# A change to a kernel

A Trainium2 kernel in raw Bass. Each change is traced through the code before it is run; then its result is given, and at the end why.

## The inputs

From the reference program:

~~~python
D_MODEL = 1024
BATCH = 1
SEQ = 512
DEPTH = 2
HEAD_DIM = 64
N_HEADS_A = 8
N_HEADS_B = 8
WIDTH_A = N_HEADS_A * HEAD_DIM
WIDTH_B = N_HEADS_B * HEAD_DIM
DILATED_CONFIGS = ((128, 1), (512, 4), (2048, 16))
SEG = 128
Q_BLOCK = 128
RET_HEADS = 4
RET_QK_DIM = D_MODEL // RET_HEADS
RET_V_DIM = 2 * D_MODEL // RET_HEADS
RET_CHUNK = 128
MLP_HIDDEN = 4 * D_MODEL
RMS_EPS = 1e-6
GN_EPS = 1e-6
EVEN_IN = 3 * WIDTH_A + 3 * WIDTH_B + N_HEADS_B
ODD_IN = 6 * D_MODEL
N_EVEN = (DEPTH + 1) // 2
N_ODD = DEPTH // 2
kernel_name = "hybrid_dilated_fox_retention_trunk"
_drawn_inputs = setup_inputs
def setup_inputs(seed: int = 0) -> dict:
    key = jax.random.key(seed)
    ks = jax.random.split(key, 12)
    f32 = jnp.float32
    out_scale = (2.0 * DEPTH) ** -0.5
    def dense(k, shape, fan_in, scale=1.0):
        return jax.random.normal(k, shape, f32) * (scale * fan_in ** -0.5)
    return {
        "x": jax.random.normal(ks[0], (BATCH, SEQ, D_MODEL), f32),
        "norm_mix_g": 1.0 + 0.02 * jax.random.normal(ks[1], (DEPTH, D_MODEL), f32),
        "norm_ffn_g": 1.0 + 0.02 * jax.random.normal(ks[2], (DEPTH, D_MODEL), f32),
        "even_w_in": dense(ks[3], (N_EVEN, D_MODEL, EVEN_IN), D_MODEL),
        "even_b_f": 2.0 + 0.5 * jax.random.normal(ks[4], (N_EVEN, N_HEADS_B), f32),
        "even_w_out": dense(ks[5], (N_EVEN, WIDTH_A + WIDTH_B, D_MODEL), WIDTH_A + WIDTH_B, out_scale),
        "odd_w_in": dense(ks[6], (N_ODD, D_MODEL, ODD_IN), D_MODEL),
        "odd_w_out": dense(ks[7], (N_ODD, 2 * D_MODEL, D_MODEL), 2 * D_MODEL, out_scale),
        "ffn_w_in": dense(ks[8], (DEPTH, D_MODEL, MLP_HIDDEN), D_MODEL),
        "ffn_w_out": dense(ks[9], (DEPTH, MLP_HIDDEN, D_MODEL), MLP_HIDDEN, out_scale),
        "final_g": 1.0 + 0.02 * jax.random.normal(ks[10], (D_MODEL,), f32),
    }
def setup_inputs(seed=0):
    import zlib
    import numpy as np
    out = dict(_drawn_inputs(seed))
    spreads = {}
    factors = {'norm_mix_g': 3.677, 'norm_ffn_g': 3.289, 'final_g': 2.927}
    for name, (base, spread) in spreads.items():
        noise = np.random.default_rng([zlib.crc32(name.encode()), seed]).standard_normal(out[name].shape)
        drawn = base * np.exp(spread * noise) if base else spread * noise
        out[name] = jnp.asarray(drawn.astype(out[name].dtype))
    for name, factor in factors.items():
        out[name] = (out[name] * factor).astype(out[name].dtype)
    return out
~~~

## The kernel

This version passes the check below. Parts that the changes do not touch are left out, as marked.

~~~python
from contextlib import ExitStack
import numpy as np
import concourse.bass as bass
from concourse import mybir
F32 = mybir.dt.float32
F32R = mybir.dt.float32r
BF16 = mybir.dt.bfloat16
ALU = mybir.AluOpType
ACT = mybir.ActivationFunctionType
P = 128
S = 512
D = 1024
TT = S // P
KT = D // P
HD = 64
WA = 512
NPAIR = 8
NHEAD = 16
NFOX = 8
RH = 4
RV = 512
HID = 4096
CHUNKS = HID // D
EPS = 1e-6
PASSES = ((0, 0), (0, 1), (1, 0))
NEG = -1e30
BIG = 3.0e38
PAN_E, PAN_M0, PAN_O, PAN_M1, PANELS = 0, 8, 24, 40, 56
JOB_E, JOB_M0, JOB_O, JOB_M1 = 0, 33, 97, 177
AEV_M0, AEV_O, AEV_M1 = 24, 56, 104
DEV_M0, DEV_O, DEV_M1 = 9, 41, 73
DEV_END = 105
E_PANELS = [("v", 0), ("qk", 0), ("qk", 1), ("qk", 2), ("v", 1), ("qk", 3), ("out", 0), ("out", 1)]
GATE_JOB = 4
def e_first_job(n):
    return 4 * n + (1 if n >= 1 else 0)
def e_job_of(pair, which):
    panel = {0: 1, 1: 2, 2: 3, 3: 5}[pair // 2]
    return e_first_job(panel) + 2 * (pair % 2) + which
def e_aev(job):
    return job + 1 if job < GATE_JOB else job
STEP_AFTER = {7: [0], 8: [1], 9: [2], 10: [3], 11: [4], 12: [5], 13: [6], 14: [7], 15: [None],
              19: [8], 21: [9], 22: [10], 23: [11], 24: [12, 13, 14, 15, None]}
UNITS = ((3,), (2, 0), (1,))
ORDER = (3, 2, 0, 1)
OFF = {3: 0, 2: 512, 0: 896, 1: 1024}
# ... lines 47 to 58 left out
TURN_AFTER_JOB = {16: 3, 24: 7}
def trunk(nc, x_in, norm_mix_g, norm_ffn_g, even_w_in, even_b_f, even_w_out, odd_w_in, odd_w_out,
# ... lines 61 to 69 left out
    with ExitStack() as ctx:
        def sb(name, shape, dt=F32):
            return ctx.enter_context(nc.sbuf_tensor(name, shape, dt))
        def sem(name):
            return ctx.enter_context(nc.semaphore(name))
        slots = [[sb(f"w_{part}{s}", [P, 8, 512], F32R) for part in ("hi", "lo")] for s in range(2)]
        raw = sb("raw", [P, 4, 2, 512])
        x = sb("x", [P, TT, D])
        hT = [sb(f"hT_{part}", [P, KT, S], F32R) for part in ("hi", "lo")]
# ... lines 79 to 81 left out
        ident = sb("ident", [P, P])
# ... lines 83 to 86 left out
        bias_f = sb("bias_f", [NFOX, 1])
# ... lines 88 to 103 left out
        delta = arena[:, 8960:9472]
        lncount = arena[:, 9472:9984]
# ... lines 106 to 108 left out
        causal = table[:, 0, 0:P]
        xn = arena[:, 4096:6144].rearrange("p (s n) -> p s n", s=2)
        junk = arena[:, 6656:7680]
        relu_sb = arena[:, 0:1024].rearrange("p (s n) -> p s n", s=2)
# ... lines 113 to 118 left out
        ATT_OFF = (0, 512, 896, 1152)
# ... lines 120 to 122 left out
        bank = [ctx.enter_context(nc.psum_tensor(f"bank{i}", [P, 512], F32)) for i in range(8)]
        raw_landed = [sem(f"raw_landed{c}") for c in range(4)]
        hi_split = sem("hi_split")
        lo_split = sem("lo_split")
        job_done = sem("job_done")
        aev = sem("aev")
        dev = sem("dev")
        x_landed = [sem(f"x_landed{t}") for t in range(TT)]
        const_landed = sem("const_landed")
        wf_landed = sem("wf_landed")
        gain_landed = sem("gain_landed")
        decay_landed = sem("decay_landed")
        consts_made = sem("consts_made")
# ... lines 136 to 141 left out
        xn_ready = sem("xn_ready")
        xnT_done = sem("xnT_done")
        hT_hi = sem("hT_hi")
        hT_lo = sem("hT_lo")
# ... lines 146 to 183 left out
        block = ctx.enter_context(nc.Block())
        @block.sync
        def _(sp):
            for t in range(TT):
                sp.dma_start(x[:, t, :], x_tiles[t]).then_inc(x_landed[t], 16)
            def quarter(n, c, srcs):
                if not (isinstance(n, int) and n == 0):
                    sp.wait_ge(lo_split, 4 * n + c - 3)
                for e, src in enumerate(srcs):
                    dst = raw[:, c, e, :]
                    if len(src.shape) == 3:
                        dst = dst.rearrange("p (w n) -> p w n", w=2)
                    sp.dma_start(dst, src).then_inc(raw_landed[c], 16)
            def plain(w, r0, c0):
                return [w[bass.ds(r0 + P * k, P), bass.ds(c0, 512)] for k in range(KT)]
            def query_key(w, c0, width):
                return [w[P * k:P * k + P, bass.ds(c0, 2 * width)].rearrange("p (w n) -> p w n", w=2)[:, :, 0:256]
                        for k in range(KT)]
            def panel(n, srcs):
                for c in range(4):
                    quarter(n, c, srcs[2 * c:2 * c + 2])
            def e_panel(n):
                kind, i = E_PANELS[n]
                if kind == "v":
                    return plain(w_even, 0, 3 * WA * i + 2 * WA)
                if kind == "qk":
                    return query_key(w_even, 3 * WA * (i // 2) + 256 * (i % 2), WA)
                return plain(w_eout, 0, 512 * i)
            panel(0, e_panel(0))
            for ap, src in ((ident, c_ident), (causal, c_causal), (delta, c_delta), (lncount, c_lncount),
                            (bias_f[:, :], even_b_f.rearrange("a f -> f a"))):
                with nc.allow_non_contiguous_dma(reason="eight biases, one a partition"):
                    sp.dma_start(ap if ap is not ident else ident[:, :], src).then_inc(const_landed, 16)
            sp.dma_start(wf[:, :, :], w_even[:, 6 * WA:6 * WA + NFOX].rearrange("(k p) n -> p k n", p=P)
                         ).then_inc(wf_landed, 16)
            for n in range(1, PAN_M0):
                panel(n, e_panel(n))
            def mlp(layer, base, c):
                w1, w2 = ffn_w_in[layer], ffn_w_out[layer]
                for e in range(2):
                    panel(base + 4 * c + e, plain(w1, 0, 1024 * c + 512 * e))
                for e in range(2):
                    panel(base + 4 * c + 2 + e, plain(w2, 1024 * c, 512 * e))
            with sp.Fori(0, CHUNKS) as c:
                mlp(0, PAN_M0, c)
            def head_qk(h):
                v = w_odd[:, 0:2 * D].rearrange("r (w n) -> r w n", w=2)
                return [v[P * k:P * k + P, :, bass.ds(256 * h, 256)] for k in range(KT)]
            def head_out(h):
                return [w_oout[bass.ds(512 * h + P * c, P), 512 * f:512 * f + 512] for c in range(4) for f in range(2)]
# ... lines 234 to 250 left out
        def _(pe):
            def job(parity, stat, mov, slot_waits, kts=KT, first=None):
                for k in range(kts):
                    slot_waits(k)
                    for n, (a, b) in enumerate(PASSES):
                        mm = pe.matmul(bank[parity][:, :] if first is None else bank[parity][0:first, :],
                                       stat(k, a), mov(k, b),
                                       start=(k == 0 and n == 0), stop=(k == kts - 1 and n == 2))
                mm.then_inc(job_done, 1)
            def nowait(k):
                pass
            def quarter_wait(n):
                def w(k):
                    if k % 2 == 0:
                        pe.wait_ge(lo_split, 4 * n + k // 2 + 1)
                return w
            def turn_xn(norm):
                for t in range(TT):
                    pe.wait_ge(xn_ready, 4 * norm + t + 1)
                    for b in range(2):
                        if t == 3:
                            pe.wait_ge(hT_lo, 8 * norm + b + 1)
                        dst = bank[2 + 2 * (t % 3) + b]
                        for k in range(4):
                            mm = pe.transpose(dst[:, P * k:P * k + P], xn[:, t % 2, P * (4 * b + k):P * (4 * b + k) + P],
                                              ident[:, :])
                        mm.then_inc(xnT_done, 1)
                pe.wait_ge(hT_lo, 8 * (norm + 1))
            pe.wait_ge(const_landed, 16 * 5)
            turn_xn(0)
            def scores_unit(h, u):
                q = 3 * h + u
                ready = ((4 * h - 1), 4 * h, 4 * h + 1)[u]
                if ready > 0:
                    pe.wait_ge(logit_ready, ready)
                if u == 0:
                    pair = h // 2
                    pe.wait_ge(aev, e_aev(e_job_of(pair, 1)))
                dst = bank[2 + q % 2]
                col = 0
                rows = slice(HD * (h % 2), HD * (h % 2) + HD)
                st = (h // 2) % 2
                fox = h >= 8
                for tb in UNITS[u]:
                    n = P * (tb + 1)
                    mm = pe.matmul(dst[:, col:col + n], qk_sb[rows, st, 0, P * tb:P * tb + P],
                                   qk_sb[rows, st, 1, 0:n], start=True, stop=not fox)
                    if fox:
                        mm = pe.matmul(dst[:, col + n - P:col + n], ident_bf[:, :], causal_bf[:, :],
                                       start=False, stop=True)
                    col += n
                mm.then_inc(score_done, 1)
            def turn_prob(h, u):
                q = 3 * h + u
# ... lines 305 to 332 left out
            def turn_output(pair):
                pe.wait_ge(o_norm, pair + 1)
                if pair:
                    pe.wait_ge(oT_lo, pair)
                for t in range(TT):
                    mm = pe.transpose(bank[7][:, P * t:P * t + P], o_sb[:, P * t:P * t + P], ident[:, :])
                mm.then_inc(oT_done, 1)
            def attention(j):
                for h, g, pair in attention_steps(j):
                    if pair is not None:
                        turn_output(pair)
                    for u in range(3):
                        if h is not None:
                            scores_unit(h, u)
                        if g is not None:
                            turn_prob(g, u)
                    if g is not None:
                        gather_values(g)
                if j in TURN_AFTER_JOB:
                    turn_output(TURN_AFTER_JOB[j])
            def e_job_free(j):
                if j < 2:
                    return
                p = j - 2
                if p == GATE_JOB:
                    pe.wait_ge(dev, 1)
                elif p < 25:
                    pe.wait_ge(aev, e_aev(p))
                else:
                    pe.wait_ge(dev, 1 + p - 24)
            pe.wait_ge(consts_made, 2)
            for n, (kind, i) in enumerate(E_PANELS):
                w = slots[n % 2]
                for q in range(4):
                    j = e_first_job(n) + q
                    e_job_free(j)
                    waits = quarter_wait(n) if q == 0 else nowait
                    if kind == "v":
                        job(j % 2, lambda k, a: hT[a][:, k, P * q:P * q + P], lambda k, b: w[b][:, k, :], waits)
                    elif kind == "qk":
                        c = 256 * (q % 2) + P * (q // 2)
                        job(j % 2, lambda k, a: w[a][:, k, c:c + P], lambda k, b: hT[b][:, k, :], waits)
                    else:
                        def both(k, waits=waits, j=j):
                            waits(k)
                            if j == e_first_job(6):
                                pe.wait_ge(oT_lo, k + 1)
                        job(j % 2, lambda k, a: oT[a][:, k, P * q:P * q + P], lambda k, b: w[b][:, k, :], both)
                    attention(j)
                if n == 0:
                    e_job_free(GATE_JOB)
                    pe.wait_ge(wf_lo, 1)
                    job(GATE_JOB % 2, lambda k, a: wf_split[a][:, k, :], lambda k, b: hT[b][:, k, :], nowait,
                        first=NFOX)
            def mlp(c, pan, jobs, avs, dvs):
                for j in range(8):
                    w = slots[j // 4]
                    if j < 2:
                        pe.wait_ge(dev, dvs + 8 * c - 1 + j)
                    else:
                        pe.wait_ge(aev, avs + 8 * c + j - 1)
                    waits = quarter_wait(pan + 4 * c + j // 4) if j % 4 == 0 else nowait
                    col = P * (j % 4)
                    job((jobs + j) % 2, lambda k, a: w[a][:, k, col:col + P], lambda k, b: hT[b][:, k, :], waits)
                for q in range(8):
                    w = slots[q // 4]
                    if q < 2:
                        pe.wait_ge(aev, avs + 8 * c + 7 + q)
                    else:
                        pe.wait_ge(dev, dvs + 8 * c + q - 1)
                    waits = quarter_wait(pan + 4 * c + 2 + q // 4) if q % 4 == 0 else nowait
                    def both(k, waits=waits, q=q):
                        waits(k)
                        if q == 0:
                            pe.wait_ge(hid_lo, (avs_hid[jobs]) + 8 * c + k + 1)
                    t = q % 4
                    job((jobs + q) % 2, lambda k, a: hid[a][:, k, P * t:P * t + P], lambda k, b: w[b][:, k, :], both)
            avs_hid = {JOB_M0: 0, JOB_M1: 32}
            turn_xn(1)
            with pe.Fori(0, CHUNKS) as c:
                mlp(c, PAN_M0, JOB_M0, AEV_M0, DEV_M0)
            turn_xn(2)
            def r_free(h, stage, q):
                if stage == "qk":
                    if q < 2:
                        pe.wait_ge(aev, AEV_O + 12 * h - 1 + q)
                    else:
                        pe.wait_ge(aev, AEV_O + 12 * h + q - 1)
                elif stage == "out":
                    if q < 2:
                        pe.wait_ge(aev, AEV_O + 12 * h + q + (-1 if isinstance(h, int) else 3))
                    else:
                        pe.wait_ge(dev, DEV_O + 8 * (h - 1) + q - 1)
                elif stage == "v":
                    if q < 2 and not (isinstance(h, int) and h == 0):
                        pe.wait_ge(dev, DEV_O + 8 * (h - 1) + 7 + q)
                    else:
                        pe.wait_ge(aev, AEV_O + 12 * h + 3 + q)
                else:
                    pe.wait_ge(aev, AEV_O + 12 * h + 7 + q)
            def r_qk(h, n, s):
                w = slots[s]
                for q in range(4):
                    r_free(h, "qk", q)
                    job((JOB_O + q) % 2, lambda k, a: w[a][:, k, P * q:P * q + P], lambda k, b: hT[b][:, k, :],
                        quarter_wait(n) if q == 0 else nowait)
            def r_vg(h, n, s, stage):
                w = slots[s]
                for q in range(4):
                    r_free(h, stage, q)
                    job((JOB_O + q) % 2, lambda k, a: hT[a][:, k, P * q:P * q + P], lambda k, b: w[b][:, k, :],
                        quarter_wait(n) if q == 0 else nowait)
            def r_scores(h):
                for s in range(4):
                    if s == 0:
                        pe.wait_ge(aev, AEV_O + 12 * h + 4)
                    if s >= 2:
                        pe.wait_ge(att_ready, 4 * h + s - 1)
                    n = S - P * s
                    for w in range(2):
                        mm = pe.matmul(bank[2 + s % 2][:, 0:n], rk_sb[:, w, P * s:P * s + P],
                                       rq_sb[:, w, P * s:S], start=(w == 0), stop=(w == 1))
                    mm.then_inc(rs_done, 1)
            def r_values(h):
                pe.wait_ge(aev, AEV_O + 12 * h + 8)
                for t in range(4):
                    pe.wait_ge(att_ready, 4 * h + t + 1)
                    for s in range(t + 1):
                        o = ATT_OFF[s] + P * (t - s)
                        mm = pe.matmul(bank[4 + t][:, :], att[:, o:o + P], v_sb[:, s, :],
                                       start=(s == 0), stop=(s == t))
                    mm.then_inc(ro_done, 1)
            def r_turn(h):
                for k in range(4):
                    if k >= 2:
                        pe.wait_ge(yT_lo, 4 * h + k - 1)
                    for t in range(4):
                        if k == 0:
                            pe.wait_ge(y_ready, 4 * h + t + 1)
                        mm = pe.transpose(bank[2 + k % 2][:, P * t:P * t + P], y_sb[:, t, P * k:P * k + P], ident[:, :])
                    mm.then_inc(yT_done, 1)
            def r_out(h, n, s, at):
                w = [slots[s][b][:, :, :].rearrange("p (k f) n -> p k (f n)", f=2) for b in range(2)]
                for q in range(8):
                    r_free(at, "out", q)
                    f, t = q // 4, q % 4
                    def waits(k, q=q):
                        if q == 0:
                            pe.wait_ge(lo_split, 4 * n + k + 1)
                            pe.wait_ge(yT_lo, 4 * h + k + 1)
                    job((JOB_O + q) % 2, lambda k, a: yT[a][:, k, P * t:P * t + P],
                        lambda k, b: w[b][:, k, 512 * f:512 * f + 512], waits, kts=4)
            r_qk(0, PAN_O, 0)
            r_vg(0, PAN_O + 1, 1, "v")
            r_scores(0)
            r_vg(0, PAN_O + 2, 0, "g")
# ... lines 489 to 496 left out
                r_values(h)
            r_turn(RH - 1)
            r_out(RH - 1, PAN_O + 15, 1, RH)
            turn_xn(3)
            with pe.Fori(0, CHUNKS) as c:
                mlp(c, PAN_M1, JOB_M1, AEV_M1, DEV_M1)
        @block.scalar
        def _(act):
            def split(n, c, slot, first_job=None):
                if first_job is not None:
                    act.wait_ge(job_done, first_job)
                act.wait_ge(raw_landed[c], 32 * n + 32)
                nc.scalar.activation(slots[slot][0][:, 2 * c:2 * c + 2, :], raw[:, c], ACT.Copy).then_inc(hi_split, 1)
            def square_sum(norm, t):
                if norm == 0:
                    act.wait_ge(x_landed[t], 16)
                else:
                    act.wait_ge(dev, (DEV_M0, DEV_O, DEV_M1, DEV_END)[norm - 1] - 3 + t)
                if norm >= 1 or t >= 1:
                    act.wait_ge(ss_ready, 4 * norm + t)
                nc.scalar.activation(junk, x[:, t, :], ACT.Square, accum_out=ssum[:, t:t + 1]).then_inc(ss_ready, 1)
            def hT_parts(norm, t):
                for b in range(2):
                    act.wait_ge(xnT_done, 8 * norm + 2 * t + b + 1)
                    nc.scalar.activation(hT[0][:, 4 * b:4 * b + 4, P * t:P * t + P],
                                         bank[2 + 2 * (t % 3) + b][:, :].rearrange("p (k n) -> p k n", k=4),
                                         ACT.Copy).then_inc(hT_hi, 1)
            def norm_tiles(norm):
                for t in range(TT):
                    square_sum(norm, t)
                    if t >= 1 and norm < 4:
                        hT_parts(norm, t - 1)
                if norm < 4:
                    hT_parts(norm, TT - 1)
            for t in range(TT):
                square_sum(0, t)
                if t >= 1:
                    hT_parts(0, t - 1)
                split(0, t, 0)
            hT_parts(0, TT - 1)
            act.wait_ge(wf_landed, 16)
            nc.scalar.activation(wf_split[0][:, :, :], wf[:, :, :], ACT.Copy).then_inc(wf_hi, 1)
            def exps(h, tbs):
                for tb in tbs:
                    c = ORDER.index(tb)
                    act.wait_ge(logit_ready, 4 * h + c + 1)
                    n = P * (tb + 1)
                    v = prob[:, h % 2, OFF[tb]:OFF[tb] + n]
                    pair, k = h // 2, 2 * tb + h % 2
                    nc.scalar.activation(v, v, ACT.Exp, bias=negmax[:, h % 2, c:c + 1], scale=-1.0,
                                         accum_out=den[:, pair % 2, k:k + 1]).then_inc(prob_ready, 1)
            def attention(j):
                for h, g, pair in attention_steps(j):
                    if pair is not None:
                        output_hi(pair)
                    if h is not None:
                        exps(h, (3, 2, 0))
                    if g is not None:
                        act.wait_ge(ptT_done, 3 * g + 3)
                        nc.scalar.activation(probT[:, OFF[1]:OFF[1] + 256], bank[4 + (3 * g + 2) % 2][:, 0:256],
                                             ACT.Copy).then_inc(pt_c, 1)
                    if h is not None:
                        exps(h, (1,))
                if j in TURN_AFTER_JOB:
                    output_hi(TURN_AFTER_JOB[j])
            def output_hi(pair):
                act.wait_ge(oT_done, pair + 1)
                nc.scalar.activation(oT[0][:, pair, :], bank[7][:, :], ACT.Copy).then_inc(oT_hi, 1)
            for n, (kind, i) in enumerate(E_PANELS):
                for q in range(4):
# ... lines 567 to 576 left out
                    if kind == "qk":
                        pair, which = 2 * i + q // 2, q % 2
                        act.wait_ge(job_done, j + 1)
                        if pair >= 2:
                            act.wait_ge(score_done, 6 * (pair - 1))
                        nc.scalar.activation(qk_sb[:, pair % 2, which, :], bank[j % 2][:, :], ACT.Copy,
                                             scale=HD ** -0.5 if which == 0 else 1.0).then_inc(aev, 1)
                    if not late:
                        attention(j)
                if n == 0:
                    act.wait_ge(gate_abs, 1)
                    nc.scalar.activation(gate[:, 2, :], gate[:, 1, :], ACT.Exp, scale=-1.0).then_inc(gate_exp, 1)
                    act.wait_ge(gate_exp, 1)
                    nc.scalar.activation(gate[:, 1, :], gate[:, 2, :], ACT.Ln, bias=1.0).then_inc(gate_ln, 1)
            def mlp(c, pan, jobs, hids, last=False):
                for j in range(8):
                    n = 4 * c + j // 4
                    split(pan + n + 1, j % 4, (j // 4 + 1) % 2, jobs + 16 * c + j if j % 4 == 0 else None)
                    act.wait_ge(job_done, jobs + 16 * c + j + 1)
                    nc.scalar.activation(relu_sb[:, j % 2, :], bank[(jobs + j) % 2][:, :], ACT.Relu).then_inc(aev, 1)
                    act.wait_ge(sq_ready, hids + 8 * c + j + 1)
                    nc.scalar.activation(hid[0][:, j, :], sq_sb[:, j % 2, :], ACT.Copy).then_inc(hid_hi, 1)
                for q in range(8):
                    if not (last and q >= 4):
                        n = 4 * c + 2 + q // 4
                        split(pan + n + 1, q % 4, (q // 4 + 1) % 2, jobs + 16 * c + 8 + q if q % 4 == 0 else None)
            norm_tiles(1)
            with act.Fori(0, CHUNKS) as c:
                mlp(c, PAN_M0, JOB_M0, 0)
            norm_tiles(2)
            def r_evac(h, n, s, stage, jobs):
                for q in range(4):
                    split(n + 1, q, 1 - s, jobs if q == 0 else None)
                    act.wait_ge(job_done, jobs + q + 1)
                    src = bank[(JOB_O + q) % 2][:, :]
                    if stage == "qk":
                        dst = (rq_sb if q < 2 else rk_sb)[:, q % 2, :]
                    else:
                        dst = (v_sb if stage == "v" else y_sb)[:, q, :]
                    nc.scalar.activation(dst, src, ACT.Silu if stage == "g" else ACT.Copy).then_inc(aev, 1)
            def r_scale(h):
                for t in range(4):
                    act.wait_ge(gn_r, 4 * h + t + 1)
                    act.wait_ge(y_part, 4 * h + t + 1)
                    nc.scalar.activation(y_sb[:, t, :], y_sb[:, t, :], ACT.Copy,
                                         scale=gn_rstd[:, t:t + 1]).then_inc(y_ready, 1)
            def r_turn(h):
                for k in range(4):
                    act.wait_ge(yT_done, 4 * h + k + 1)
                    nc.scalar.activation(yT[0][:, k, :], bank[2 + k % 2][:, :], ACT.Copy).then_inc(yT_hi, 1)
            def r_out_split(n, s, jobs):
                for c in range(4):
                    split(n + 1, c, 1 - s, jobs if c == 0 else None)
# ... lines 630 to 641 left out
            r_turn(RH - 1)
            r_out_split(PAN_O + 15, 1, JOB_O + 72)
            norm_tiles(3)
            with act.Fori(0, CHUNKS - 1) as c:
                mlp(c, PAN_M1, JOB_M1, 32)
            mlp(CHUNKS - 1, PAN_M1, JOB_M1, 32, last=True)
            norm_tiles(4)
        @block.vector
        def _(dve):
            def split(n, c, slot):
                dve.wait_ge(hi_split, 4 * n + c + 1)
                nc.vector.tensor_tensor(slots[slot][1][:, 2 * c:2 * c + 2, :], raw[:, c],
                                        slots[slot][0][:, 2 * c:2 * c + 2, :].bitcast(F32),
                                        ALU.subtract).then_inc(lo_split, 1)
            def variance(norm, t):
                dve.wait_ge(ss_ready, 4 * norm + t + 1)
                nc.vector.tensor_scalar(var[:, t:t + 1], ssum[:, t:t + 1], 1.0 / D, EPS, ALU.mult,
                                        ALU.add).then_inc(var_ready, 1)
            def normed(norm, t):
                if t == 0:
                    dve.wait_ge(gain_landed, 16 * (norm + 1))
                dve.wait_ge(rstd_ready, 4 * norm + t + 1)
                if norm < 4 and t >= 2:
                    dve.wait_ge(xnT_done, 8 * norm + 2 * (t - 2) + 2)
                if norm == 4 and t >= 2:
                    dve.wait_ge(out_saved[t % 2], 16)
                nc.vector.scalar_tensor_tensor(out=xn[:, t % 2, :], in0=x[:, t, :], scalar=rstd[:, t:t + 1],
                                               in1=gain[:, :], op0=ALU.mult, op1=ALU.mult).then_inc(xn_ready, 1)
            def hT_parts(norm, t):
                for b in range(2):
                    dve.wait_ge(hT_hi, 8 * norm + 2 * t + b + 1)
                    hi = hT[0][:, 4 * b:4 * b + 4, P * t:P * t + P].bitcast(F32)
                    nc.vector.tensor_tensor(hT[1][:, 4 * b:4 * b + 4, P * t:P * t + P],
                                            bank[2 + 2 * (t % 3) + b][:, :].rearrange("p (k n) -> p k n", k=4),
                                            hi, ALU.subtract).then_inc(hT_lo, 1)
            def residual(parity, f, t, jobs_done):
                dve.wait_ge(job_done, jobs_done)
                v = x[:, t, 512 * f:512 * f + 512]
                nc.vector.tensor_tensor(v, bank[parity][:, :], v, ALU.add).then_inc(dev, 1)
            def norm_tiles(norm, last_residual=None):
                for t in range(TT):
                    if last_residual is not None:
                        last_residual(t)
                    variance(norm, t)
                    normed(norm, t)
                    if t >= 1 and norm < 4:
                        hT_parts(norm, t - 1)
                if norm < 4:
                    hT_parts(norm, TT - 1)
            for t in range(TT):
                variance(0, t)
                normed(0, t)
                if t >= 1:
                    hT_parts(0, t - 1)
                split(0, t, 0)
            hT_parts(0, TT - 1)
            dve.wait_ge(const_landed, 16 * 5)
            nc.vector.tensor_copy(ident_bf[:, :], ident[:, :]).then_inc(consts_made, 1)
            nc.vector.tensor_copy(causal_bf[:, :], causal).then_inc(consts_made, 1)
            dve.wait_ge(wf_hi, 1)
            nc.vector.tensor_tensor(wf_split[1][:, :, :], wf[:, :, :], wf_split[0][:, :, :].bitcast(F32),
# ... lines 703 to 724 left out
            def copy_probT(g, u):
                dve.wait_ge(ptT_done, 3 * g + u + 1)
                o = OFF[UNITS[u][0]]
                nc.vector.tensor_copy(probT[:, o:o + 512], bank[4 + (3 * g + u) % 2][:, :]).then_inc(pt_ab, 1)
# ... lines 729 to 742 left out
            def output_lo(pair):
                dve.wait_ge(oT_hi, pair + 1)
                nc.vector.tensor_tensor(oT[1][:, pair, :], bank[7][:, :], oT[0][:, pair, :].bitcast(F32),
                                        ALU.subtract).then_inc(oT_lo, 1)
            def attention(j):
                for h, g, pair in attention_steps(j):
                    if pair is not None:
                        output_lo(pair)
                    for u in range(3):
                        if h is not None:
                            logits(h, u)
                        if g is not None and u < 2:
                            copy_probT(g, u)
                    if g is not None and g % 2 == 1:
                        normalise(g // 2)
                if j in TURN_AFTER_JOB:
                    output_lo(TURN_AFTER_JOB[j])
# ... lines 760 to 787 left out
            def mlp(c, pan, jobs, avs, hids, norm=None):
                for j in range(8):
                    split(pan + 4 * c + j // 4 + 1, j % 4, (j // 4 + 1) % 2)
                    dve.wait_ge(hid_lo, hids + 8 * c + j - 1) if (hids or j >= 2 or not isinstance(c, int)) else None
                    dve.wait_ge(aev, avs + 8 * c + j + 1)
                    nc.vector.tensor_tensor(sq_sb[:, j % 2, :], relu_sb[:, j % 2, :], relu_sb[:, j % 2, :],
                                            ALU.mult).then_inc(sq_ready, 1)
                    dve.wait_ge(hid_hi, hids + 8 * c + j + 1)
                    nc.vector.tensor_tensor(hid[1][:, j, :], sq_sb[:, j % 2, :], hid[0][:, j, :].bitcast(F32),
                                            ALU.subtract).then_inc(hid_lo, 1)
                for q in range(8):
                    if not (norm == 4 and q >= 4):
                        split(pan + 4 * c + 3 + q // 4, q % 4, (q // 4 + 1) % 2)
                    residual((jobs + q) % 2, q // 4, q % 4, jobs + 16 * c + 8 + q + 1)
                    if norm is not None and q >= 4:
                        t = q % 4
                        variance(norm, t)
                        normed(norm, t)
                        if t >= 1 and norm < 4:
                            hT_parts(norm, t - 1)
                if norm is not None and norm < 4:
                    hT_parts(norm, TT - 1)
# ... lines 810 to 813 left out
            def r_split(n, s):
                for c in range(4):
                    split(n + 1, c, 1 - s)
            def r_decay(h, table_row):
                for s in range(4):
                    n = S - P * s
                    dve.wait_ge(rs_done, 4 * h + s + 1)
                    nc.vector.tensor_tensor(att[:, ATT_OFF[s]:ATT_OFF[s] + n], bank[2 + s % 2][:, 0:n],
                                            table_row(n), ALU.mult).then_inc(att_ready, 1)
            def r_norm(h):
                def stats(t):
                    nc.vector.bn_stats(gn_stats[:, t, :], bank[4 + t][:, :]).then_inc(gn_st, 1)
                def aggregate(t):
                    nc.vector.bn_aggr(gn_mv[:, t, :], gn_stats[:, t, :]).then_inc(gn_ag, 1)
# ... lines 828 to 848 left out
            def r_turn(h):
                for k in range(4):
                    dve.wait_ge(yT_hi, 4 * h + k + 1)
                    nc.vector.tensor_tensor(yT[1][:, k, :], bank[2 + k % 2][:, :], yT[0][:, k, :].bitcast(F32),
                                            ALU.subtract).then_inc(yT_lo, 1)
            def r_out(n, s, jobs, norm=None):
                for q in range(8):
                    if q % 2 == 0:
                        split(n + 1, q // 2, 1 - s)
                    residual((JOB_O + q) % 2, q // 4, q % 4, jobs + q + 1)
                    if norm is not None and q >= 4:
                        t = q % 4
                        variance(norm, t)
                        normed(norm, t)
                        if t >= 1:
                            hT_parts(norm, t - 1)
                if norm is not None:
                    hT_parts(norm, TT - 1)
# ... lines 867 to 887 left out
        def _(pool):
            nc.gpsimd.memset(half_neg[:, :], -0.5).then_inc(half_made, 1)
            def load_gain(norm):
                if norm:
                    pool.wait_ge(xn_ready, 4 * norm)
                pool.dma_start(gain[:, :], gains[norm].to_broadcast([P, D])).then_inc(gain_landed, 16)
            def inv_std(norm):
                for t in range(TT):
                    pool.wait_ge(var_ready, 4 * norm + t + 1)
                    nc.gpsimd.tensor_tensor(rstd[:, t:t + 1], var[:, t:t + 1], half_neg[:, :],
                                            ALU.pow).then_inc(rstd_ready, 1)
            load_gain(0)
            pool.wait_ge(half_made, 1)
            inv_std(0)
            load_gain(1)
            for h in range(8):
                if h == 0:
                    pool.wait_ge(consts_made, 2)
                if h >= 2:
                    pool.wait_ge(logit_ready, 4 * (h - 1))
                nc.gpsimd.tensor_scalar(table[:, h % 2, :], delta, -(2.0 ** -(h + 1)), None,
                                        ALU.mult).then_inc(table_tmp, 1)
                pool.wait_ge(table_tmp, h + 1)
                nc.gpsimd.tensor_tensor(table[:, h % 2, :], table[:, h % 2, :], lncount, ALU.add).then_inc(table_ready, 1)
                if h == 1:
                    pool.wait_ge(negc_ready, 1)
                    pool.dma_start(negc_dram, negc).then_inc(negc_saved, 16)
            pool.wait_ge(negc_saved, 16)
            for h in range(8, 16):
                pool.wait_ge(logit_ready, 4 * (h - 1))
                pool.dma_start(table[:, h % 2, :], negc_dram[h - 8:h - 7, :].to_broadcast([P, S])
                               ).then_inc(bias_landed[h % 2], 16)
            inv_std(1)
            load_gain(2)
            pool.dma_start(decay, c_decay).then_inc(decay_landed, 16)
            inv_std(2)
            load_gain(3)
            def gn_inv_std(h):
                for t in range(4):
                    pool.wait_ge(gn_v, 4 * h + t + 1)
                    nc.gpsimd.tensor_tensor(gn_rstd[:, t:t + 1], gn_var[:, t:t + 1], half_neg[:, :],
                                            ALU.pow).then_inc(gn_r, 1)
            with pool.Fori(0, RH) as h:
                gn_inv_std(h)
            inv_std(3)
            load_gain(4)
            inv_std(4)
_INS = ["x", "norm_mix_g", "norm_ffn_g", "even_w_in", "even_b_f", "even_w_out", "odd_w_in", "odd_w_out",
# ... lines 936 to 940 left out
    causal = np.where(np.arange(P)[None, :] > p, NEG, 0.0).astype(np.float32)
    dist = p + (S - P) - j
    count = (dist >= 0) * ((dist <= 128) * 1 + (dist % 4 == 0) + (dist % 16 == 0))
    lncount = np.where(count > 0, np.log(np.maximum(count, 1)), NEG).astype(np.float32)
# ... lines 945 to 950 left out
def kernel(**inputs):
# ... lines 952 to 955 left out
    for name, a in [(n, inputs[n]) for n in _INS] + list(constants().items()):
        a = np.ascontiguousarray(a)
        arrays[f"in_{name}"] = a
        args.append(nc.dram_tensor(f"in_{name}", a.shape, mybir.dt.from_np(a.dtype), kind="ExternalInput").ap())
    args.append(nc.dram_tensor("out_0", (1, S, D), F32, kind="ExternalOutput").ap())
    negc_dram = nc.dram_tensor("negc_dram", (NFOX, S), F32, kind="Internal").ap()
# ... lines 962 to 965 left out
~~~

## The check

Each version is built for the chip and then run in the instruction-level simulator with its race detector on. The run must end, and the outputs must be finite and agree with the reference within bounds. A version can fail by a data race, a semaphore race, a deadlock, NaN or inf, wrong values, a read of memory that it has not written, or a refusal by the build. The simulator fills memory that was never written with NaN and refuses most reads of bytes that still belong to an earlier tile.

## Change 1, to the kernel above

~~~diff
--- before.py
+++ after.py
@@ -32,6 +32,8 @@
 DEV_END = 105
 E_PANELS = [("v", 0), ("qk", 0), ("qk", 1), ("qk", 2), ("v", 1), ("qk", 3), ("out", 0), ("out", 1)]
 GATE_JOB = 4
+def first_bank(jobs, q):
+    return 2 + q if q < 2 else (jobs + q) % 2
 def e_first_job(n):
     return 4 * n + (1 if n >= 1 else 0)
 def e_job_of(pair, which):
@@ -128,6 +130,7 @@
         aev = sem("aev")
         dev = sem("dev")
         x_landed = [sem(f"x_landed{t}") for t in range(TT)]
+        ident_landed = sem("ident_landed")
         const_landed = sem("const_landed")
         wf_landed = sem("wf_landed")
         gain_landed = sem("gain_landed")
@@ -184,7 +187,7 @@
         block = ctx.enter_context(nc.Block())
         @block.sync
         def _(sp):
-            for t in range(TT):
+            def load_x(t):
                 sp.dma_start(x[:, t, :], x_tiles[t]).then_inc(x_landed[t], 16)
             def quarter(n, c, srcs):
                 if not (isinstance(n, int) and n == 0):
@@ -209,11 +212,19 @@
                 if kind == "qk":
                     return query_key(w_even, 3 * WA * (i // 2) + 256 * (i % 2), WA)
                 return plain(w_eout, 0, 512 * i)
-            panel(0, e_panel(0))
-            for ap, src in ((ident, c_ident), (causal, c_causal), (delta, c_delta), (lncount, c_lncount),
-                            (bias_f[:, :], even_b_f.rearrange("a f -> f a"))):
-                with nc.allow_non_contiguous_dma(reason="eight biases, one a partition"):
-                    sp.dma_start(ap if ap is not ident else ident[:, :], src).then_inc(const_landed, 16)
+            load_x(0)
+            sp.dma_start(ident[:, :], c_ident).then_inc(ident_landed, 16)
+            first = e_panel(0)
+            quarter(0, 0, first[0:2])
+            load_x(1)
+            for c in range(1, 4):
+                quarter(0, c, first[2 * c:2 * c + 2])
+            load_x(2)
+            load_x(3)
+            with nc.allow_non_contiguous_dma(reason="eight biases, one a partition"):
+                for dst, src in ((causal, c_causal), (delta, c_delta), (lncount, c_lncount),
+                                 (bias_f[:, :], even_b_f.rearrange("a f -> f a"))):
+                    sp.dma_start(dst, src).then_inc(const_landed, 16)
             sp.dma_start(wf[:, :, :], w_even[:, 6 * WA:6 * WA + NFOX].rearrange("(k p) n -> p k n", p=P)
                          ).then_inc(wf_landed, 16)
             for n in range(1, PAN_M0):
@@ -264,20 +275,38 @@
                     if k % 2 == 0:
                         pe.wait_ge(lo_split, 4 * n + k // 2 + 1)
                 return w
-            def turn_xn(norm):
-                for t in range(TT):
-                    pe.wait_ge(xn_ready, 4 * norm + t + 1)
-                    for b in range(2):
-                        if t == 3:
-                            pe.wait_ge(hT_lo, 8 * norm + b + 1)
-                        dst = bank[2 + 2 * (t % 3) + b]
-                        for k in range(4):
-                            mm = pe.transpose(dst[:, P * k:P * k + P], xn[:, t % 2, P * (4 * b + k):P * (4 * b + k) + P],
-                                              ident[:, :])
-                        mm.then_inc(xnT_done, 1)
-                pe.wait_ge(hT_lo, 8 * (norm + 1))
-            pe.wait_ge(const_landed, 16 * 5)
-            turn_xn(0)
+            def turn_xn(norm, t):
+                pe.wait_ge(xn_ready, 4 * norm + t + 1)
+                for b in range(2):
+                    if t >= 2:
+                        pe.wait_ge(hT_lo, 8 * norm + 2 * (t - 2) + b + 1)
+                    dst = bank[4 + 2 * (t % 2) + b]
+                    for k in range(4):
+                        mm = pe.transpose(dst[:, P * k:P * k + P],
+                                          xn[:, t % 2, P * (4 * b + k):P * (4 * b + k) + P], ident[:, :])
+                    mm.then_inc(xnT_done, 1)
+            def first_panel(norm, n, slot):
+                w = slots[slot]
+                jobs, devs = {1: (JOB_M0, DEV_M0), 2: (JOB_O, DEV_O), 3: (JOB_M1, DEV_M1)}[norm]
+                turn_xn(norm, 2)
+                for half in range(2):
+                    pe.wait_ge(hT_lo, 8 * norm + 4 * half + 4)
+                    for q in range(4):
+                        if half == 0 and q == 2:
+                            turn_xn(norm, 3)
+                            pe.wait_ge(dev, devs)
+                        dst = bank[first_bank(jobs, q)]
+                        c = 256 * half
+                        for k in range(KT):
+                            if half == 0 and q == 0 and k % 2 == 0:
+                                pe.wait_ge(lo_split, 4 * n + k // 2 + 1)
+                            for i, (a, b) in enumerate(PASSES):
+                                mm = pe.matmul(dst[:, c:c + 256], w[a][:, k, P * q:P * q + P],
+                                               hT[b][:, k, c:c + 256],
+                                               start=(k == 0 and i == 0), stop=(k == KT - 1 and i == 2))
+                        if half == 1:
+                            mm.then_inc(job_done, 1)
+            pe.wait_ge(ident_landed, 16)
             def scores_unit(h, u):
                 q = 3 * h + u
                 ready = ((4 * h - 1), 4 * h, 4 * h + 1)[u]
@@ -291,6 +320,8 @@
                 rows = slice(HD * (h % 2), HD * (h % 2) + HD)
                 st = (h // 2) % 2
                 fox = h >= 8
+                if h == 8 and u == 0:
+                    pe.wait_ge(consts_made, 2)
                 for tb in UNITS[u]:
                     n = P * (tb + 1)
                     mm = pe.matmul(dst[:, col:col + n], qk_sb[rows, st, 0, P * tb:P * tb + P],
@@ -360,11 +391,14 @@
                     pe.wait_ge(aev, e_aev(p))
                 else:
                     pe.wait_ge(dev, 1 + p - 24)
-            pe.wait_ge(consts_made, 2)
             for n, (kind, i) in enumerate(E_PANELS):
                 w = slots[n % 2]
                 for q in range(4):
                     j = e_first_job(n) + q
+                    if n == 0:
+                        for t in ((0, 1), (2,), (3,), ())[q]:
+                            turn_xn(0, t)
+                        pe.wait_ge(hT_lo, 2 * (q + 1))
                     e_job_free(j)
                     waits = quarter_wait(n) if q == 0 else nowait
                     if kind == "v":
@@ -378,14 +412,18 @@
                             if j == e_first_job(6):
                                 pe.wait_ge(oT_lo, k + 1)
                         job(j % 2, lambda k, a: oT[a][:, k, P * q:P * q + P], lambda k, b: w[b][:, k, :], both)
+                        if i == 1 and q in (1, 2):
+                            turn_xn(1, q - 1)
                     attention(j)
                 if n == 0:
                     e_job_free(GATE_JOB)
                     pe.wait_ge(wf_lo, 1)
                     job(GATE_JOB % 2, lambda k, a: wf_split[a][:, k, :], lambda k, b: hT[b][:, k, :], nowait,
                         first=NFOX)
-            def mlp(c, pan, jobs, avs, dvs):
-                for j in range(8):
+            def mlp(c, pan, jobs, avs, dvs, first=None, last=None):
+                if first is not None:
+                    first_panel(first, pan, 0)
+                for j in range(0 if first is None else 4, 8):
                     w = slots[j // 4]
                     if j < 2:
                         pe.wait_ge(dev, dvs + 8 * c - 1 + j)
@@ -407,11 +445,13 @@
                             pe.wait_ge(hid_lo, (avs_hid[jobs]) + 8 * c + k + 1)
                     t = q % 4
                     job((jobs + q) % 2, lambda k, a: hid[a][:, k, P * t:P * t + P], lambda k, b: w[b][:, k, :], both)
+                    if last is not None and q in (5, 6):
+                        turn_xn(last, q - 5)
             avs_hid = {JOB_M0: 0, JOB_M1: 32}
-            turn_xn(1)
-            with pe.Fori(0, CHUNKS) as c:
+            mlp(0, PAN_M0, JOB_M0, AEV_M0, DEV_M0, first=1)
+            with pe.Fori(1, CHUNKS - 1) as c:
                 mlp(c, PAN_M0, JOB_M0, AEV_M0, DEV_M0)
-            turn_xn(2)
+            mlp(CHUNKS - 1, PAN_M0, JOB_M0, AEV_M0, DEV_M0, last=2)
             def r_free(h, stage, q):
                 if stage == "qk":
                     if q < 2:
@@ -482,7 +522,9 @@
                             pe.wait_ge(yT_lo, 4 * h + k + 1)
                     job((JOB_O + q) % 2, lambda k, a: yT[a][:, k, P * t:P * t + P],
                         lambda k, b: w[b][:, k, 512 * f:512 * f + 512], waits, kts=4)
-            r_qk(0, PAN_O, 0)
+                    if isinstance(at, int) and q in (6, 7):
+                        turn_xn(3, q - 6)
+            first_panel(2, PAN_O, 0)
             r_vg(0, PAN_O + 1, 1, "v")
             r_scores(0)
             r_vg(0, PAN_O + 2, 0, "g")
@@ -497,8 +539,8 @@
                 r_values(h)
             r_turn(RH - 1)
             r_out(RH - 1, PAN_O + 15, 1, RH)
-            turn_xn(3)
-            with pe.Fori(0, CHUNKS) as c:
+            mlp(0, PAN_M1, JOB_M1, AEV_M1, DEV_M1, first=3)
+            with pe.Fori(1, CHUNKS) as c:
                 mlp(c, PAN_M1, JOB_M1, AEV_M1, DEV_M1)
         @block.scalar
         def _(act):
@@ -519,7 +561,7 @@
                 for b in range(2):
                     act.wait_ge(xnT_done, 8 * norm + 2 * t + b + 1)
                     nc.scalar.activation(hT[0][:, 4 * b:4 * b + 4, P * t:P * t + P],
-                                         bank[2 + 2 * (t % 3) + b][:, :].rearrange("p (k n) -> p k n", k=4),
+                                         bank[4 + 2 * (t % 2) + b][:, :].rearrange("p (k n) -> p k n", k=4),
                                          ACT.Copy).then_inc(hT_hi, 1)
             def norm_tiles(norm):
                 for t in range(TT):
@@ -528,12 +570,18 @@
                         hT_parts(norm, t - 1)
                 if norm < 4:
                     hT_parts(norm, TT - 1)
-            for t in range(TT):
-                square_sum(0, t)
-                if t >= 1:
-                    hT_parts(0, t - 1)
-                split(0, t, 0)
-            hT_parts(0, TT - 1)
+            square_sum(0, 0)
+            split(0, 0, 0)
+            square_sum(0, 1)
+            hT_parts(0, 0)
+            split(0, 1, 0)
+            hT_parts(0, 1)
+            split(0, 2, 0)
+            split(0, 3, 0)
+            square_sum(0, 2)
+            square_sum(0, 3)
+            hT_parts(0, 2)
+            hT_parts(0, 3)
             act.wait_ge(wf_landed, 16)
             nc.scalar.activation(wf_split[0][:, :, :], wf[:, :, :], ACT.Copy).then_inc(wf_hi, 1)
             def exps(h, tbs):
@@ -588,12 +636,13 @@
                     nc.scalar.activation(gate[:, 2, :], gate[:, 1, :], ACT.Exp, scale=-1.0).then_inc(gate_exp, 1)
                     act.wait_ge(gate_exp, 1)
                     nc.scalar.activation(gate[:, 1, :], gate[:, 2, :], ACT.Ln, bias=1.0).then_inc(gate_ln, 1)
-            def mlp(c, pan, jobs, hids, last=False):
+            def mlp(c, pan, jobs, hids, last=False, first=False):
                 for j in range(8):
+                    parity = first_bank(jobs, j) if first else (jobs + j) % 2
                     n = 4 * c + j // 4
                     split(pan + n + 1, j % 4, (j // 4 + 1) % 2, jobs + 16 * c + j if j % 4 == 0 else None)
                     act.wait_ge(job_done, jobs + 16 * c + j + 1)
-                    nc.scalar.activation(relu_sb[:, j % 2, :], bank[(jobs + j) % 2][:, :], ACT.Relu).then_inc(aev, 1)
+                    nc.scalar.activation(relu_sb[:, j % 2, :], bank[parity][:, :], ACT.Relu).then_inc(aev, 1)
                     act.wait_ge(sq_ready, hids + 8 * c + j + 1)
                     nc.scalar.activation(hid[0][:, j, :], sq_sb[:, j % 2, :], ACT.Copy).then_inc(hid_hi, 1)
                 for q in range(8):
@@ -601,14 +650,15 @@
                         n = 4 * c + 2 + q // 4
                         split(pan + n + 1, q % 4, (q // 4 + 1) % 2, jobs + 16 * c + 8 + q if q % 4 == 0 else None)
             norm_tiles(1)
-            with act.Fori(0, CHUNKS) as c:
+            mlp(0, PAN_M0, JOB_M0, 0, first=True)
+            with act.Fori(1, CHUNKS) as c:
                 mlp(c, PAN_M0, JOB_M0, 0)
             norm_tiles(2)
             def r_evac(h, n, s, stage, jobs):
                 for q in range(4):
                     split(n + 1, q, 1 - s, jobs if q == 0 else None)
                     act.wait_ge(job_done, jobs + q + 1)
-                    src = bank[(JOB_O + q) % 2][:, :]
+                    src = bank[first_bank(JOB_O, q) if isinstance(h, int) and stage == "qk" else (JOB_O + q) % 2][:, :]
                     if stage == "qk":
                         dst = (rq_sb if q < 2 else rk_sb)[:, q % 2, :]
                     else:
@@ -642,7 +692,8 @@
             r_turn(RH - 1)
             r_out_split(PAN_O + 15, 1, JOB_O + 72)
             norm_tiles(3)
-            with act.Fori(0, CHUNKS - 1) as c:
+            mlp(0, PAN_M1, JOB_M1, 32, first=True)
+            with act.Fori(1, CHUNKS - 1) as c:
                 mlp(c, PAN_M1, JOB_M1, 32)
             mlp(CHUNKS - 1, PAN_M1, JOB_M1, 32, last=True)
             norm_tiles(4)
@@ -672,7 +723,7 @@
                     dve.wait_ge(hT_hi, 8 * norm + 2 * t + b + 1)
                     hi = hT[0][:, 4 * b:4 * b + 4, P * t:P * t + P].bitcast(F32)
                     nc.vector.tensor_tensor(hT[1][:, 4 * b:4 * b + 4, P * t:P * t + P],
-                                            bank[2 + 2 * (t % 3) + b][:, :].rearrange("p (k n) -> p k n", k=4),
+                                            bank[4 + 2 * (t % 2) + b][:, :].rearrange("p (k n) -> p k n", k=4),
                                             hi, ALU.subtract).then_inc(hT_lo, 1)
             def residual(parity, f, t, jobs_done):
                 dve.wait_ge(job_done, jobs_done)
@@ -688,14 +739,23 @@
                         hT_parts(norm, t - 1)
                 if norm < 4:
                     hT_parts(norm, TT - 1)
-            for t in range(TT):
+            def norm_of(t):
                 variance(0, t)
                 normed(0, t)
-                if t >= 1:
-                    hT_parts(0, t - 1)
-                split(0, t, 0)
-            hT_parts(0, TT - 1)
-            dve.wait_ge(const_landed, 16 * 5)
+            norm_of(0)
+            split(0, 0, 0)
+            norm_of(1)
+            hT_parts(0, 0)
+            split(0, 1, 0)
+            hT_parts(0, 1)
+            split(0, 2, 0)
+            split(0, 3, 0)
+            norm_of(2)
+            norm_of(3)
+            hT_parts(0, 2)
+            hT_parts(0, 3)
+            dve.wait_ge(ident_landed, 16)
+            dve.wait_ge(const_landed, 16 * 4)
             nc.vector.tensor_copy(ident_bf[:, :], ident[:, :]).then_inc(consts_made, 1)
             nc.vector.tensor_copy(causal_bf[:, :], causal).then_inc(consts_made, 1)
             dve.wait_ge(wf_hi, 1)
~~~

### Trace

1. The hunks in order.
 - `first_bank`: jobs 0 and 1 of a first panel go to banks 2 and 3, the rest by parity.
 - `ident_landed` is new.
 - SP: reordered loads, with `const_landed` now receiving four DMAs.
 - PE: `turn_xn(norm, t)` on banks 4 to 7, new `first_panel`, and `consts_made` moved to h == 8.
 - PE: norm 0 is interleaved with panel 0; norms 1, 2 and 3 turn tiles 0 and 1 inside the preceding jobs.
 - PE: `mlp` loops are peeled (0 / Fori(1,3) / 3, and 0 / Fori(1,4)).
 - ACT: new transpose banks, new prologue order, peeled `mlp`, and `r_evac` bank choice.
 - DVE: new transpose banks, new prologue order, and the `ident_landed` plus `16 * 4` waits.

2. SP. `load_x(0..3)` still puts 16 on each `x_landed[t]`. Quarter c of panel 0 puts 32 on `raw_landed[c]`, matching `32 * n + 32`. The constants are causal, delta, lncount and bias_f: 64 in all, which the DVE wait `16 * 4` asks for in full. Is any printed wait still at 80? None is. Hidden lines might hold one, and they do not decide here. Panel 1 quarters wait on `lo_split` 1 to 4, all reached in the prologue.

3. Prologue deadlock? ACT does square 0, split 0, square 1, hT 0, split 1, hT 1, splits 2 and 3, squares 2 and 3, hT 2, hT 3. DVE does norm 0, split 0, norm 1, hT 0, split 1, hT 1, splits 2 and 3, norm 2, norm 3, hT 2, hT 3.
 - PE at q=0 turns tiles 0 and 1 (`xn_ready` 1, 2), waits `hT_lo` 2, and runs job 0 on `lo_split` 1 to 4, none of which needs tile 2.
 - At q=1, `turn_xn(0,2)` waits `xn_ready` 3 and `hT_lo` 1, 2, then `hT_lo` 4.
 - At q=2, `turn_xn(0,3)` waits `hT_lo` 3, 4, then `hT_lo` 6. Only then does `e_job_free(2)` want `aev` 1. ACT evacuates job 0 after its `hT_parts(0,3)`, which needs `xnT_done` 8, and the turn just issued supplies that.
 - At q=3, `hT_lo` 8. DVE's `normed(0,2)` needs `xnT_done` 2 and `normed(0,3)` needs 4, both supplied at q=0.
No cycle.

4. Data in the prologue. Job q reads `hT[a][:, k, P*q:P*q+P]`, tile q only, after `hT_lo` 2(q+1), while ACT and DVE write other tiles' columns. Transposes use banks 4,5 / 6,7 / 4,5 / 6,7 and jobs use banks 0 and 1. The rewrite of bank 4 waits `hT_lo` 1, which follows the ACT read through `hT_hi`. Disjoint.

5. Does anything before h == 8 read `ident_bf` or `causal_bf` unguarded? In `scores_unit` they are read only under `fox`, after the new wait. The f32 `ident` is guarded by `ident_landed`. `turn_prob` and `gather_values` are partly left out. PE also waits `wf_lo` after panel 0, an increment DVE issues after both copies, and VectorE is strict FIFO in the Trainium skill's account of the queues. The pool still waits `consts_made` 2 before overwriting the causal table.

6. Norm 1 in panel 7, jobs 29 to 32, residual counts `dev` 6 to 9. After job 30, `turn_xn(1,0)` needs `xn_ready` 5, so residual 29 (`dev` 6) and ACT's square at `DEV_M0 - 3` = 6. Job 31 waits `dev` 6. After it, `turn_xn(1,1)` needs `xn_ready` 6, and DVE does `normed(1,1)` before `hT_parts(1,0)`. Job 32 waits `dev` 7. DVE and ACT bodies for this panel are partly left out; the printed `norm_tiles` order fits. Banks 4 to 7 were attention's: bank 7's readers finished by the `oT_lo` 8 that job 25 awaits, and the last step is after job 24.

7. Is hT still read when ACT writes it early? Panel 7 reads oT, the mlp second half reads hid, and `r_out` reads yT. Earlier hT readers precede the transpose on PE, whose matmuls complete in program order, and ACT waits on `xnT_done`. No overlap.

8. Norm 2 in mlp(3). Job q=6 waits `dev` 9+24+5 = 38, which is residual 4. `turn_xn(2,0)` follows q=5 and needs only residual 4. `turn_xn(2,1)` follows q=6 and needs residual 5, which precedes DVE's `hT_parts(2,0)`. Job 7 waits 39, residual 5. ACT finishes its splits before `norm_tiles(2)`; they wait at most `job_done` jobs+16c+12, before job q=4 of this half. It closes.

9. Norm 3 in the final `r_out`. Job q=6 waits `dev` 41+24+5 = 70, residual 4. After it `turn_xn(3,0)` needs residual 4. Job 7 waits 71, residual 5, which DVE does ahead of `hT_parts(3,0)`. After it comes `turn_xn(3,1)`. DVE's residual 6 and `normed(3,2)` need `xnT_done` 26, given by the first turn. Banks 4 to 7 last held the head's values; `r_turn` awaited `y_ready` 4h+4. The middle `r_out` calls are in left-out lines; `isinstance(at, int)` matches the distinction `r_free` already draws.

10. `first_panel`, JOB_M0 = 33. Banks are q=0: 2, q=1: 3, q=2: 35%2 = 1, q=3: 0. `turn_xn(1,2)` waits `hT_lo` 9, 10; half 0 waits 12 and reads columns 0:256, tiles 0 and 1. Can `hT_lo` 12 arrive? DVE's `hT_parts(1)` follows `normed(2)`, which needs the tile-0 turn, already done. At q=2 `turn_xn(1,3)` precedes the wait `dev` 9, which frees banks 0 and 1; half 1 waits 16. JOB_O = 97 and JOB_M1 = 177 are odd too, with `dev` 41 and 73. Banks 2 and 3 are free: scores were consumed before the out panels, and for norm 3 `yT_lo` 4h+4 was awaited.

11. Does half 1's `start=True` spoil half 0? The Trainium skill's PSUM page says `first_mm` clears bits of the whole bank, not data. Half 0's group in that bank is complete with `stop`, and columns 0:256 are never accumulated again. The two halves are sequential in each bank, and 256 fp32 columns at offset 256 stay in one bank.

12. Counts and slots. `job_done` rises only in half 1, four times, each after the bank's full content. Slot 0 is overwritten by ACT's split only at `job_done` jobs+4, after q=3 half 1. Slot 1 is overwritten at jobs+0, panel 7's jobs done. `lo_split` waits are complete after q=0 half 0.

13. Evacuation. ACT `mlp(first=True)` reads banks 2, 3, 1, 0, then j=4 is (37)%2 = 1. PE j=4 waits `aev` avs+3 (bank 1 read as third), and j=5 waits avs+4 for bank 0. Retention: `r_vg(0,"v")` q=0 in bank 1 waits AEV_O+3, q=1 waits +4. `r_scores(0)` writes banks 2 and 3 after AEV_O+4, all four reads. The `r_evac` test depends on an integer h for head 0; its calls are left out, and PE's head 0 is the only printed peeled qk.

14. Peeling. PE covers 0, 1–2, 3 and 0, 1–3; ACT covers 0, 1–3 and 0, 1–2, 3. At c=1, j=0 waits `dev` dvs+7, residual 6 in bank 1. `avs_hid` is set before its first call. xn in the arena is overwritten no earlier, since later writers follow `job_done`, hence all turns.

15. No fault found. The riskiest access is the half-bank accumulation in banks 2, 3, 1, 0 started before all residuals are done; `pe.wait_ge(dev, devs)` at q=2 closes it, with `hT_lo` 8·norm+4 and +8 for the operands. What remains is the left-out evacuation and panel-7 code. The forecast is a pass.

Verdict before the run: it passes the check (chance of passing: 87 in 100).

### Result

The version passed the check.

## Why change 1 passed

A near version failed with a data race:

~~~text
PsumBankConflict: PSUM bank conflict (core 0): DVE READ(bank0) and the earlier PE WRITE(bank0) both use PSUM bank 0, partitions 0-31, and nothing orders them: the earlier instruction is PE instruction #1298 and engine DVE is only synchronized with PE instructions through #1288.
Prior Instruction I-2577 :  PE Matmult out=[dt.float32@bank0_set:[[512, 128], [1, 256]]] in=[dt.float32r@hT_lo_set:[[4096, 128], [1, 256]], dt.float32r@w_hi0_set:[[4096, 128], [1, 128]]] start_tensor_calc=False stop_tensor_calc=False tile_size=(128, 128) tile_position=(0, 0) 
[cut]
~~~

From that version to this one:

~~~diff
--- before.py
+++ after.py
@@ -33,4 +33,6 @@
 E_PANELS = [("v", 0), ("qk", 0), ("qk", 1), ("qk", 2), ("v", 1), ("qk", 3), ("out", 0), ("out", 1)]
 GATE_JOB = 4
+def first_bank(jobs, q):
+    return 2 + q if q < 2 else (jobs + q) % 2
 def e_first_job(n):
     return 4 * n + (1 if n >= 1 else 0)
@@ -286,4 +288,5 @@
             def first_panel(norm, n, slot):
                 w = slots[slot]
+                jobs, devs = {1: (JOB_M0, DEV_M0), 2: (JOB_O, DEV_O), 3: (JOB_M1, DEV_M1)}[norm]
                 turn_xn(norm, 2)
                 for half in range(2):
@@ -292,4 +295,6 @@
                         if half == 0 and q == 2:
                             turn_xn(norm, 3)
+                            pe.wait_ge(dev, devs)
+                        dst = bank[first_bank(jobs, q)]
                         c = 256 * half
                         for k in range(KT):
@@ -297,5 +302,5 @@
                                 pe.wait_ge(lo_split, 4 * n + k // 2 + 1)
                             for i, (a, b) in enumerate(PASSES):
-                                mm = pe.matmul(bank[q][:, c:c + 256], w[a][:, k, P * q:P * q + P],
+                                mm = pe.matmul(dst[:, c:c + 256], w[a][:, k, P * q:P * q + P],
                                                hT[b][:, k, c:c + 256],
                                                start=(k == 0 and i == 0), stop=(k == KT - 1 and i == 2))
@@ -634,5 +639,5 @@
             def mlp(c, pan, jobs, hids, last=False, first=False):
                 for j in range(8):
-                    parity = j if first and j < 4 else (jobs + j) % 2
+                    parity = first_bank(jobs, j) if first else (jobs + j) % 2
                     n = 4 * c + j // 4
                     split(pan + n + 1, j % 4, (j // 4 + 1) % 2, jobs + 16 * c + j if j % 4 == 0 else None)
@@ -654,5 +659,5 @@
                     split(n + 1, q, 1 - s, jobs if q == 0 else None)
                     act.wait_ge(job_done, jobs + q + 1)
-                    src = bank[q if isinstance(h, int) and stage == "qk" else (JOB_O + q) % 2][:, :]
+                    src = bank[first_bank(JOB_O, q) if isinstance(h, int) and stage == "qk" else (JOB_O + q) % 2][:, :]
                     if stage == "qk":
                         dst = (rq_sb if q < 2 else rk_sb)[:, q % 2, :]
~~~

The place most likely to break is the start of `first_panel`. PE enters it while DVE may still be adding the last two residuals out of banks 1 and 0. For norm 1 these are jobs 31 and 32, whose reads bring `dev` to 8 and 9. Before that point PE has waited on `dev` for at most 7. `turn_xn(norm, 2)` then waits for tile 2's `xn_ready`, which follows the residual out of bank 1, so at the panel's first matmul only the last residual, out of bank 0, can still be open.

This version sends q=0 and q=1 to banks 2 and 3. It executes `pe.wait_ge(dev, devs)`, 9 for norm 1, before q=2 and q=3 write banks 1 and 0.

The near version wrote `bank[q]`, with no `dev` wait in the panel. The message shows a PE write of `bank0`, 256 columns wide, from `w_hi0` and `hT_lo`, unordered with a DVE read of bank 0. That read is likely the `residual` call of the last job before the panel. Which norm it was is not shown.

The earlier kernel was safe because `mlp` waited `dvs + 8 * c - 1 + j`, 8 and then 9, before its first two jobs. At the retention start the `aev` waits of `r_free` do not count residuals; there `turn_xn(2)` ended with `pe.wait_ge(hT_lo, 8 * (norm + 1))`, which DVE reaches only after the last residual.

The deciding rule comes from the message, and the PSUM page agrees: two engines on one bank and the same 32-partition quadrant must be ordered, whichever columns they touch. ACT reads the same banks through `first_bank`, and `job_done` rises only in half 1.

The trace in hindsight. The forecast was right. Step 10 decided it, by placing the first two jobs in banks 2 and 3 and finding the `dev` wait before banks 1 and 0. Step 10 gives its reason for banks 2 and 3 only for norms 1 and 3; at norm 2 they last held the first panel of norm 1, read by ACT long before. Steps 5, 6, 9, 13 and 14 rested partly on left-out lines: attention and panel-7 bodies, `r_norm`, the middle `r_out` calls, the `r_evac` calls and the arena layout. The pass settles these doubts for the simulator; no chip run is shown.

To carry over. When the first matmuls of a new phase are moved ahead of the previous phase's last PSUM reads, list the banks those readers still hold and check that PE either writes other banks or waits for the final read count first. Check too that the evacuating engine uses the same bank mapping.
